# A change to a kernel

A Trainium2 kernel in Tile for eight cores. Each change is traced through the code before it is run; then its result is given, and at the end why.

## The inputs

From the reference program:

~~~python
D_MODEL = 1024
BATCH = 1
SEQ = 256
DEPTH = 1
N_ATTN_HEADS = 8
ATTN_HEAD_DIM = 64
ATTN_WIDTH = N_ATTN_HEADS * ATTN_HEAD_DIM
MOBA_BLOCK = 256
MOBA_TOPK = 3
Q_BLOCK = 128
GMLP_GROUPS = 8
GMLP_GROUP_DIM = 64
GMLP_WIDTH = GMLP_GROUPS * GMLP_GROUP_DIM
GMLP_CHUNK = 128
IN_SPLITS = (ATTN_WIDTH, 2 * ATTN_WIDTH, 3 * ATTN_WIDTH,
             3 * ATTN_WIDTH + GMLP_WIDTH, 3 * ATTN_WIDTH + 2 * GMLP_WIDTH,
             3 * ATTN_WIDTH + 2 * GMLP_WIDTH + D_MODEL)
IN_COLS = 3 * ATTN_WIDTH + 2 * GMLP_WIDTH + 2 * D_MODEL
PEER_HEADS = 8
PEER_N_KEYS = 128
PEER_N_EXPERTS = PEER_N_KEYS * PEER_N_KEYS
PEER_QUERY_DIM = 256
PEER_HALF = PEER_QUERY_DIM // 2
PEER_TOPK = 16
PEER_TOKEN_BLOCK = 128
ALPHA = float((2.0 * DEPTH) ** 0.25)
BETA = float((8.0 * DEPTH) ** -0.25)
LN_EPS = 1e-5
kernel_name = 'moba_gmlp_peer_deepnorm_adaln_block'
_drawn_inputs = setup_float32
def setup_float32(seed: int = 0) -> dict:
    key = jax.random.key(0)
    ks = jax.random.split(key, 24)
    L, D = DEPTH, D_MODEL
    nrm = lambda k, shape, s: jax.random.normal(k, shape, jnp.float32) * s
    return {
        'x': nrm(ks[0], (BATCH, SEQ, D), 1.0),
        'c': nrm(ks[1], (BATCH, D), 1.0),
        'w_cond': nrm(ks[2], (L, D, 6 * D), 0.2 * D ** -0.5),
        'b_cond': nrm(ks[3], (L, 6 * D), 0.01),
        'w_in': nrm(ks[4], (L, D, IN_COLS), D ** -0.5),
        'w_attn_up': nrm(ks[5], (L, ATTN_WIDTH, D), ATTN_WIDTH ** -0.5),
        'w_gmlp_up': nrm(ks[6], (L, GMLP_WIDTH, D), GMLP_WIDTH ** -0.5),
        'w_out': nrm(ks[7], (L, D, D), BETA * D ** -0.5),
        'sgu_ln_g': 1.0 + nrm(ks[8], (L, GMLP_GROUPS, GMLP_GROUP_DIM), 0.02),
        'sgu_ln_b': nrm(ks[9], (L, GMLP_GROUPS, GMLP_GROUP_DIM), 0.02),
        'w_spatial': nrm(ks[10], (L, GMLP_GROUPS, GMLP_CHUNK, GMLP_CHUNK), 0.5 * GMLP_CHUNK ** -0.5),
        'b_spatial': 1.0 + nrm(ks[11], (L, GMLP_GROUPS, GMLP_CHUNK), 0.02),
        'ln1_g': 1.0 + nrm(ks[12], (L, D), 0.02),
        'ln1_b': nrm(ks[13], (L, D), 0.02),
        'w_peer_q': nrm(ks[14], (L, D, PEER_HEADS * PEER_QUERY_DIM), D ** -0.5),
        'peer_sub_keys': nrm(ks[15], (L, PEER_HEADS, 2, PEER_N_KEYS, PEER_HALF), PEER_HALF ** -0.5),
        'peer_u': nrm(ks[16], (L, PEER_N_EXPERTS, D), D ** -0.5),
        'peer_v': nrm(ks[17], (L, PEER_N_EXPERTS, D), BETA),
        'ln2_g': 1.0 + nrm(ks[18], (L, D), 0.02),
        'ln2_b': nrm(ks[19], (L, D), 0.02),
    }
def setup_float32(seed=0):
    import zlib
    import numpy as np
    out = dict(_drawn_inputs(seed))
    spreads = {}
    factors = {'sgu_ln_g': 15.884,
     'sgu_ln_b': 17.181,
     'b_spatial': 3.417,
     'ln2_g': 24.55,
     'ln2_b': 23.992}
    for name, (base, spread) in spreads.items():
        noise = np.random.default_rng([zlib.crc32(name.encode()), seed]).standard_normal(out[name].shape)
        drawn = base * np.exp(spread * noise) if base else spread * noise
        out[name] = __import__('jax').numpy.asarray(drawn.astype(out[name].dtype))
    for name, factor in factors.items():
        out[name] = (out[name] * factor).astype(out[name].dtype)
    return out
def setup_inputs():
    return {k: jnp.asarray(v).astype(jnp.bfloat16) for k, v in setup_float32(0).items()}
~~~

## The kernel

This version passes the check below.

~~~python
import ml_dtypes
import numpy as np
from concourse import mybir, bass
AX = ("core_a", "core_b", "hbm")
RG = [list(range(8))]
BF = mybir.dt.bfloat16
H = mybir.dt.float16
F32 = mybir.dt.float32
I32 = mybir.dt.int32
ALU = mybir.AluOpType
ACT = mybir.ActivationFunctionType
X_AXIS = mybir.AxisListType.X
ALPHA = float(2.0 ** 0.25)
EPS = 1e-5
NC = 60
def input_shard_spec():
    return {
        "c": (None, AX),
        "w_cond": (None, AX, None),
        "w_attn_up": (None, None, AX),
        "w_gmlp_up": (None, None, AX),
        "sgu_ln_g": (None, AX, None),
        "sgu_ln_b": (None, AX, None),
        "w_spatial": (None, AX, None, None),
        "b_spatial": (None, AX, None),
        "w_out": (None, AX, None),
        "w_peer_q": (None, None, AX),
        "peer_sub_keys": (None, AX, None, None, None),
        "peer_u": (None, AX, None),
        "peer_v": (None, AX, None),
    }
def _bias():
    q = np.arange(128)
    bias = np.full((8, 128, 384), -1e30, np.float32)
    for h in range(8):
        sl = 2.0 ** -(h + 1)
        for tile, off, nk in ((0, 0, 128), (1, 128, 256)):
            t = q[:, None] + 128 * tile
            k = np.arange(nk)[None, :]
            bias[h, :, off:off + nk] = np.where(t >= k, -sl * (t - k), -1e30)
    return bias.astype(ml_dtypes.bfloat16)
def _codes():
    code = [b for b in range(16)]
    code += [a * 16 + b for a in (1, 2, 3) for b in range(8)]
    code += [a * 16 + b for a in (4, 5, 6, 7) for b in range(3)]
    code += [a * 16 for a in range(8, 16)]
    assert len(code) == NC
    need = {a * 16 + b for a in range(16) for b in range(16) if (a + 1) * (b + 1) <= 16}
    assert need <= set(code)
    return code
def _consts():
    p = np.arange(128)
    ident = np.eye(128, dtype=np.float32)
    selm = (np.arange(136)[None, :] == 7 + 8 * (p[:, None] % 16)).astype(np.float32)
    qm = np.where(p[:, None] // 8 == p[None, :] // 8, 1.0 / 1024, 0.0).astype(np.float32)
    cd = np.broadcast_to(np.array(_codes(), dtype=np.float32), (128, NC))
    f = np.concatenate([selm, qm, cd], axis=1).astype(ml_dtypes.bfloat16)
    return ident.astype(ml_dtypes.bfloat16), f
def kernel(tc, ins, outs):
    nc = tc.nc
    V, S, G, T, Y = nc.vector, nc.scalar, nc.gpsimd, nc.tensor, nc.sync
    out = outs[0]
    id_np, cf_np = _consts()
    bias_t = nc.inline_tensor(_bias(), name="alibi_bias")
    id_t = nc.inline_tensor(id_np, name="const_id")
    cf_t = nc.inline_tensor(cf_np, name="const_f")
    SYNC = mybir.DependencyInfo(mybir.DependencyClass.Sync, mybir.DependencyReason.DATA)
    def after(inst, other):
        tc.add_manual_dep(inst.ins, other.ins.name, SYNC, reason="issue order of bulk loads")
        return inst
    from contextlib import ExitStack
    with ExitStack() as es:
        P1 = es.enter_context(tc.sbuf_pool(name="persist", bufs=1))
        UR = es.enter_context(tc.sbuf_pool(name="uraw", bufs=7))
        OH = es.enter_context(tc.sbuf_pool(name="oh", bufs=2))
        PSA = es.enter_context(tc.psum_pool(name="psa", bufs=2))
        PSW = es.enter_context(tc.psum_pool(name="psw", bufs=1))
        PSU = es.enter_context(tc.psum_pool(name="psu", bufs=2))
        PSB = es.enter_context(tc.psum_pool(name="psb", bufs=3))
        def sb(name, shape, dt, tag=None):
            return P1.tile(shape, dt, name=name, tag=tag or name)
        def ps(name, shape, dt=F32):
            return PSA.tile(shape, dt, name=name, tag="psa")
        def psu(name, shape, dt=F32):
            return PSU.tile(shape, dt, name=name, tag="psu")
        def psb(name, shape, dt=F32):
            return PSB.tile(shape, dt, name=name, tag="psb")
        modp1 = sb("modp1", [128, 16], F32)
        modp2 = [sb(f"modp2{j}", [128, (8, 24)[j]], F32) for j in range(2)]
        modr1 = sb("modr1", [128, 8, 16], F32)
        modr2 = [sb(f"modr2{j}", [128, 8, (8, 24)[j]], F32) for j in range(2)]
        cat = sb("cat", [128, 256], H)
        catr = sb("catr", [128, 8, 256], H)
        mrg = sb("mrg", [128, 256], H)
        h2 = sb("h2", [128, 8, 32], H)
        h2r = sb("h2r", [128, 8, 8, 32], H)
        info = [sb(f"info{h}", [48, 128], H) for h in range(2)]
        infor = [sb(f"infor{h}", [128, 3, 16], H) for h in range(2)]
        gs = [sb("gs0", [128, 8, 16, 16], H)]
        gr = [sb(f"gr{h}", [128, 8, 16, 16], H) for h in range(2)]
        pp = [sb(f"pp{h}", [128, 1024], H) for h in range(2)]
        pr0 = gr[0][:].rearrange("p s a b -> p (s a b)")[:, 0:1024].rearrange("p (s d) -> p s d", s=8)
        pr1 = [sb(f"pr1{i}", [128, n], H) for i, n in enumerate((512, 384, 128))]
        fin = [sb(f"fin{h}", [128, 128], BF) for h in range(2)]
        finr = [sb(f"finr{h}", [64, 8, 256], BF) for h in range(2)]
        shared = [modr1, catr, h2r] + modr2 + infor + gr + pr1 + finr
        cT = sb("cT", [128, 1], BF)
        S.dma_start(out=cT[:], in_=ins["c"][0].unsqueeze(1))
        x_sb = sb("x_sb", [128, 2, 1024], BF, "xw0")
        xd = ins["x"][0]
        Y.dma_start(out=x_sb[:, 0, :], in_=xd[0:128, :])
        Y.dma_start(out=x_sb[:, 1, :], in_=xd[128:256, :])
        wc = sb("wc", [128, 6144], BF, "big")
        S.dma_start(out=wc[:, 0:2048], in_=ins["w_cond"][0][:, 0:2048])
        identb = sb("identb", [128, 128], BF)
        Y.dma_start(out=identb[:], in_=id_t[:, :])
        vrow = sb("vrow", [16, 128], BF)
        Y.dma_start(out=vrow[:], in_=ins["b_cond"][0][0:2048].rearrange("(a p) -> a p", p=128))
        pid = Y.partition_id()
        wsrc = sb("wsrc", [128, 512], H)
        V.memset(wsrc[:], 0.0)
        onesb = sb("onesb", [1, 64], BF)
        G.memset(onesb[:], 1.0)
        negh = sb("negh", [128, 2], F32)
        G.memset(negh[:], -0.5)
        epst = sb("epst", [128, 1], F32)
        G.memset(epst[:], EPS)
        onesm = sb("onesm", [128, 128], BF)
        G.memset(onesm[:], 1.0 / 1024)
        ones1 = sb("ones1", [128, 128], BF)
        G.memset(ones1[:], 1.0)
        scr = sb("scr", [128, 1], F32)
        def rsqrt(o, v, n):
            V.tensor_scalar(o, v, EPS, None, op0=ALU.add)
            G.tensor_tensor(o, o, negh[:, 0:n], op=ALU.pow)
        cc = es.enter_context(tc.collective(replica_groups=RG, shared_outs=[t[:] for t in shared], sems=24))
        sem = cc.sems
        nx = [0]
        def xchg(dst, src, **kw):
            k = nx[0]
            nx[0] += 1
            inc = cc.remote_dma_broadcast_einops(dst, src, remote_sem=sem[k], **kw)
            cc.wait_inc(sem[k], inc, acquire=[dst])
        es.enter_context(tc.manual_schedule(engines={mybir.EngineType.PE, mybir.EngineType.DVE, mybir.EngineType.Activation, mybir.EngineType.Pool, mybir.EngineType.SP}))
        S.activation(scr[:], epst[:], ACT.Gelu)
        cth = sb("cth", [128, 1], F32)
        S.activation(cth[:], cT[:], ACT.Tanh, scale=0.5)
        cs = sb("cs", [128, 1], H)
        pwm = PSW.tile([128, 512], F32, name="pwm")
        def warm(n):
            for _ in range(n):
                T.matmul(pwm[:], wsrc[:, 0:128], wsrc[:], start=True, stop=True)
        for _ in range(5):
            T.matmul(pwm[:], wsrc[:, 0:128], x_sb[:, 1, 0:512], start=True, stop=True)
        vt_ps = psu("vt_ps", [128, 16], BF)
        T.transpose(vt_ps[:], vrow[:], identb[0:16, 0:16])
        vt8 = sb("vt8", [128, 48], F32)
        vg = sb("vg", [128, 16], F32)
        win = ins["w_in"][0].rearrange("(k p) c -> p k c", p=128)
        wqk = sb("wqk", [128, 8, 128], BF, "wqkd")
        wgu = sb("wgu", [128, 8, 64], BF)
        wvg = sb("wvg", [128, 8, 128], BF, "wvg_sE")
        wga = sb("wga", [128, 8, 128], BF, "wga_gt2r")
        wgg = sb("wgg", [128, 8, 128], BF, "wgg_x1z")
        Y.dma_start(out=wvg[:, :, 0:64], in_=win[:, :, bass.ds(pid * 64 + 1024, 64)])
        Y.dma_start(out=wvg[:, :, 64:128], in_=win[:, :, bass.ds(pid * 64 + 2048, 64)])
        xn = sb("xn", [128, 2, 1024], H, "xw1")
        st = sb("st", [128, 2, 2, 6], F32)
        mv = sb("mv", [128, 2, 2], F32)
        rs = sb("rs", [128, 2], F32)
        def xstats(i):
            for j in range(2):
                V.bn_stats(st[:, i, j, :], x_sb[:, i, 512 * j:512 * j + 512])
        def xaggr(i):
            V.bn_aggr(mv[:, i, :], st[:, i].rearrange("p a b -> p (a b)"))
            rsqrt(rs[:, i:i + 1], mv[:, i, 1:2], 1)
        def xnorm(i):
            V.tensor_scalar(xn[:, i, :], x_sb[:, i, :], mv[:, i, 0:1], rs[:, i:i + 1], op0=ALU.subtract, op1=ALU.mult)
        identh = sb("identh", [128, 128], H)
        xstats(0)
        nb = sb("nb", [128, 1], F32)
        V.scalar_tensor_tensor(cs[:], cth[:], 1.0, cT[:], op0=ALU.add, op1=ALU.mult)
        xaggr(0)
        G.tensor_scalar(nb[:], mv[:, 0, 0:1], rs[:, 0:1], -1.0, op0=ALU.mult, op1=ALU.mult)
        S.activation(xn[:, 0, :], x_sb[:, 0, :], ACT.Identity, scale=rs[:, 0:1], bias=nb[:])
        xstats(1)
        V.bn_aggr(mv[:, 1, :], st[:, 1].rearrange("p a b -> p (a b)"))
        V.tensor_scalar(vt8[:, 0:16], vt_ps[:], 0.125, None, op0=ALU.mult)
        rsqrt(rs[:, 1:2], mv[:, 1, 1:2], 1)
        V.tensor_scalar(vt8[:, 8:16], vt8[:, 8:16], 0.125, None, op0=ALU.add)
        pm1 = psu("pm1", [128, 16])
        for j in range(16):
            pm1_mm = T.matmul(pm1[:, j:j + 1], wc[:, 128 * j:128 * j + 128], cs[:], start=True, stop=True)
        warm(1)
        mp1 = V.scalar_tensor_tensor(modp1[:], pm1[:], 0.5, vt8[:, 0:16], op0=ALU.mult, op1=ALU.add)
        xchg(modr1[:], modp1[:], repeat="R p f -> S p R f")
        V.tensor_copy(identh[:], identb[:])
        xnorm(1)
        Y.dma_start(out=wqk[:, :, 0:64], in_=win[:, :, bass.ds(pid * 64, 64)])
        after(Y.dma_start(out=wqk[:, :, 64:128], in_=win[:, :, bass.ds(pid * 64 + 512, 64)]), mp1)
        wsp = sb("wsp", [128, 128], BF)
        Y.dma_start(out=wsp[:], in_=ins["w_spatial"][0, 0])
        bias = sb("bias", [128, 384], BF)
        Y.dma_start(out=bias[:], in_=bias_t[bass.ds(pid, 1), :, :].rearrange("a p f -> p (a f)"))
        bsp = sb("bsp", [1, 128], BF)
        sgb = sb("sgb", [128, 2, 64], BF)
        Y.dma_start(out=bsp[:], in_=ins["b_spatial"][0])
        Y.dma_start(out=wgu[:], in_=win[:, :, bass.ds(pid * 64 + 1536, 64)])
        Y.dma_start(out=wga[:], in_=win[:, :, bass.ds(pid * 128 + 2560, 128)])
        Y.dma_start(out=sgb[:, 0, :], in_=ins["sgu_ln_g"][0].broadcast_to([128, 64]))
        Y.dma_start(out=sgb[:, 1, :], in_=ins["sgu_ln_b"][0].broadcast_to([128, 64]))
        Y.dma_start(out=wgg[:], in_=win[:, :, bass.ds(pid * 128 + 3584, 128)])
        def load_wc(j):
            return Y.dma_start(out=wc[:, 2048 + 1024 * j:3072 + 1024 * j], in_=ins["w_cond"][0][:, 2048 + 1024 * j:3072 + 1024 * j])
        load_wc(0)
        wup = sb("wup", [128, 8, 128], BF, "wup_s2")
        Y.dma_start(out=wup[0:64], in_=ins["w_attn_up"][0].rearrange("(r p) c -> p r c", p=64))
        Y.dma_start(out=wup[64:128], in_=ins["w_gmlp_up"][0].rearrange("(r p) c -> p r c", p=64))
        xo = sb("xo", [32, 1024], BF)
        Y.dma_start(out=xo[:], in_=xd[bass.ds(pid * 32, 32), :])
        vraw = sb("vraw", [128, 6, 8], BF)
        Y.dma_start(out=vraw[:, 0:4, :], in_=ins["b_cond"][0][2048:6144].rearrange("(m p k) -> p m k", m=4, k=8))
        Y.dma_start(out=vraw[:, 4, :], in_=ins["ln1_g"][0].rearrange("(p k) -> p k", k=8))
        Y.dma_start(out=vraw[:, 5, :], in_=ins["ln1_b"][0].rearrange("(p k) -> p k", k=8))
        xb = [psb("xt0", [128, 2, 256], H), psb("xt1", [128, 2, 256], H), psu("xt2", [128, 2, 256], H), psu("xt3", [128, 1, 256], H), psb("xt4", [128, 1, 256], H)]
        xt = [xb[k // 2][:, k % 2] for k in range(6)] + [xb[3][:, 0], xb[4][:, 0]]
        for i in range(2):
            for k in range(8):
                T.transpose(xt[k][:, 128 * i:128 * i + 128], xn[:, i, 128 * k:128 * k + 128], identh[:])
        wspm = sb("wspm", [128, 128], BF)
        G.affine_select(wspm[:], wsp[:], pattern=[[-1, 128]], compare_op=ALU.is_ge, fill=0.0, base=0, channel_multiplier=1)
        ms1 = sb("ms1", [128, 16], F32)
        V.tensor_reduce(ms1[:], modr1[:].rearrange("p r c -> p c r"), axis=X_AXIS, op=ALU.add)
        hT = sb("hT", [128, 8, 256], H, "hTgs")
        for k in range(8):
            if k in (0, 1, 4, 5, 6):
                V.tensor_scalar(hT[:, k, :], xt[k], ms1[:, 8 + k:9 + k], ms1[:, k:k + 1], op0=ALU.mult, op1=ALU.add)
            else:
                S.activation(hT[:, k, :], xt[k], ACT.Identity, bias=ms1[:, k:k + 1], scale=ms1[:, 8 + k:9 + k])
        pvg = ps("pvg", [128, 2, 128])
        pqk = ps("pqk", [128, 256])
        KO = (0, 2, 1, 3, 4, 5, 6, 7)
        for n, k in enumerate(KO):
            for i in range(2):
                T.matmul(pvg[:, i, :], hT[:, k, 128 * i:128 * i + 128], wvg[:, k, :], start=(n == 0 and i == 0), stop=(n == 7), skip_group_check=True)
        for n, k in enumerate(KO):
            T.matmul(pqk[:], wqk[:, k, :], hT[:, k, :], start=(n == 0), stop=(n == 7))
        def zmm(po, w, ks=range(8)):
            for k in ks:
                T.matmul(po, w[:, k, :], hT[:, k, :], start=(k == 0), stop=(k == 7))
        pS = [psb(f"pS{i}", [128, 256]) for i in range(2)]
        QT = ((0, 128), (128, 256))
        for i, (o, n) in enumerate(QT):
            T.matmul(pS[i][:, 0:n], identb[:], bias[:, o:o + n], start=True, stop=False)
        pwt = psu("pwt", [128, 128], BF)
        T.transpose(pwt[:], wspm[:], identb[:])
        pgu = psu("pgu", [128, 256])
        zmm(pgu[64:128, :], wgu, range(3))
        gv = sb("gv", [128, 2, 64], F32)
        S.activation(gv[:], pvg[:, :, 64:128], ACT.Gelu)
        S.activation(scr[:], epst[:], ACT.Exp)
        st2 = sb("st2", [128, 2, 6], F32)
        mv2 = sb("mv2", [128, 2, 2], F32)
        rs2 = sb("rs2", [128, 2], F32)
        vv = sb("vv", [128, 2, 64], H)
        vvb = sb("vvb", [128, 2, 64], H)
        for i in range(2):
            V.bn_stats(st2[:, i, :], gv[:, i, :])
        qT = sb("qT", [64, 256], H)
        kT = sb("kT", [64, 256], H)
        vsb = sb("vsb", [128, 2, 64], H)
        wspT = sb("wspT", [128, 128], BF)
        V.tensor_scalar(qT[:], pqk[0:64, :], 0.125, None, op0=ALU.mult)
        V.tensor_copy(kT[:], pqk[64:128, :])
        V.tensor_copy(vsb[:], pvg[:, :, 0:64])
        V.tensor_copy(wspT[:], pwt[:])
        for i in range(2):
            V.bn_aggr(mv2[:, i, :], st2[:, i, :])
        rsqrt(rs2[:], mv2[:, :, 1], 2)
        for i, (o, n) in enumerate(QT):
            T.matmul(pS[i][:, 0:n], qT[:, 128 * i:128 * i + 128], kT[:, 0:n], start=False, stop=True)
        zmm(pgu[64:128, :], wgu, range(3, 8))
        pr_ = sb("pr_", [128, 384], F32)
        prb = sb("prb", [128, 384], H)
        mx = sb("mx", [128, 2], F32)
        sm = sb("sm", [128, 2], F32)
        ptp = [psb(f"ptp{i}", [128, n // 128, 128], H) for i, (o, n) in enumerate(QT)]
        ptb = sb("ptb", [128, 3, 128], H)
        for i, (o, n) in enumerate(QT):
            V.tensor_reduce(mx[:, i:i + 1], pS[i][:, 0:n], axis=X_AXIS, op=ALU.max, negate=True)
            S.activation(pr_[:, o:o + n], pS[i][:, 0:n], ACT.Exp, bias=mx[:, i:i + 1], accum_out=sm[:, i:i + 1])
        S.activation(scr[:], epst[:], ACT.Gelu)
        guT = sb("guT", [128, 256], F32)
        S.activation(guT[64:128, :], pgu[64:128, :], ACT.Gelu)
        def soft(i):
            o, n = QT[i]
            V.reciprocal(sm[:, i:i + 1], sm[:, i:i + 1])
            V.tensor_scalar(prb[:, o:o + n], pr_[:, o:o + n], sm[:, i:i + 1], None, op0=ALU.mult)
            for b in range(n // 128):
                j = o // 128 + b
                T.transpose(ptp[i][:, b, :], prb[:, 128 * j:128 * j + 128], identh[:])
        sg = sb("sg", [128, 2, 256], H)
        pgate = ps("pgate", [128, 256])
        def vvn(i):
            V.tensor_scalar(vv[:, i, :], gv[:, i, :], mv2[:, i, 0:1], rs2[:, i:i + 1], op0=ALU.subtract, op1=ALU.mult)
        psv = psu("psv", [128, 256])
        for i in range(2):
            T.matmul(psv[64:128, 128 * i:128 * i + 128], onesb[:], bsp[:], start=(i == 0), stop=False, skip_group_check=True)
        zmm(pgate[:], wga, range(3))
        soft(0)
        vvn(0)
        vvn(1)
        zmm(pgate[:], wga, range(3, 8))
        soft(1)
        pgate2 = psb("pgate2", [128, 256])
        V.tensor_tensor(vv[:], vv[:], sgb[:, 0:1, :].broadcast_to([128, 2, 64]), op=ALU.mult)
        V.tensor_copy(ptb[:, 0:1], ptp[0][:])
        V.tensor_tensor(vvb[:], vv[:], sgb[:, 1:2, :].broadcast_to([128, 2, 64]), op=ALU.add)
        V.tensor_copy(ptb[:, 1:3], ptp[1][:])
        for i in range(2):
            T.matmul(psv[64:128, 128 * i:128 * i + 128], vvb[:, i, :], wspT[:], start=False, stop=(i == 1), skip_group_check=True)
        pat = ps("pat", [64, 256])
        T.matmul(pat[:, 0:128], vsb[:, 0, :], ptb[:, 0, :], start=True, stop=True)
        T.matmul(pat[:, 128:256], vsb[:, 0, :], ptb[:, 1, :], start=True, stop=False)
        T.matmul(pat[:, 128:256], vsb[:, 1, :], ptb[:, 2, :], start=False, stop=True)
        V.tensor_tensor(cat[64:128, :], psv[64:128, :], guT[64:128, :], op=ALU.mult)
        xchg(catr[64:128], cat[64:128, :], repeat="R p f -> S p R f")
        cat_s = S.copy(cat[0:64, :], pat[:])
        xchg(catr[0:64], cat[0:64, :], repeat="R p f -> S p R f")
        wout = sb("wout", [128, 1024], BF, "wv")
        after(Y.dma_start(out=wout[:], in_=ins["w_out"][0]), cat_s)
        urs = {}
        VT = ((0,), (5,), (6,), (7,), (11,), (12, 13), (14, 15))
        vset = sum(VT, ())
        u_gate = [None]
        def u_dma(**kw):
            r = Y.dma_start(**kw)
            if u_gate[0] is not None:
                after(r, u_gate[0])
            return r
        def u_load(il):
            g0 = [g for g in VT if il in g]
            n = len(g0[0]) if g0 else 1
            t = UR.tile([128, 1024], BF, name="ur", tag="ur") if n == 1 else sb("ur2", [128, 1024 * n], BF, {12: "xw1", 14: "xw0"}[il])
            if not g0:
                urs[il] = t[:]
                return Y.dma_start(out=t[:], in_=ins["peer_u"][0][128 * il:128 * il + 128, :])
            for i in range(n):
                urs[il + i] = t[:, 1024 * i:1024 * i + 1024]
            for a in range(4):
                r = u_dma(out=t[32 * a:32 * a + 32].rearrange("p (g d) -> p g d", d=256),
                                in_=ins["peer_u"][0][128 * il:128 * il + 128 * n, 256 * a:256 * a + 256].rearrange("(g j) d -> j g d", j=32))
            return r
        def u_vt(il):
            V.transpose(uT[:, il].rearrange("p k e -> p (k e)").bitcast(F32).rearrange("p (b g j) -> p b g j", b=4, g=4),
                        urs[il].bitcast(F32).rearrange("p (g i b) -> p b g i", g=4, b=4))
        def u_vtg(il):
            o = uT[:, il].rearrange("p k e -> p (k e)").bitcast(F32).rearrange("p (b g j) -> p b g j", b=4, g=4)
            i = urs[il].bitcast(F32).rearrange("p (g i b) -> p b g i", g=4, b=4)
            for b in range(4):
                V.transpose(o[:, b], i[:, b])
                yield
        def u_st(il, k):
            if il not in vset:
                return uT[:, il, k, :]
            return uT[:, il].rearrange("p k e -> p (k e)").rearrange("p (b e two) -> p b e two", b=4, two=2)[:, k // 2, :, k % 2]
        vm = vt8[:, 16:48]
        G.tensor_scalar(vm, vraw[:, 0:4, :].rearrange("p m k -> p (m k)"), 0.125, None, op0=ALU.mult)
        for lo in (0, 16):
            G.tensor_scalar(vm[:, lo:lo + (16 if lo else 8)], vm[:, lo:lo + (16 if lo else 8)], 0.125, None, op0=ALU.add)
        G.tensor_copy(vg[:], vraw[:, 4:6, :].rearrange("p m k -> p (m k)"))
        zmm(pgate2[:], wgg)
        S.activation(sg[:, 0, :], pgate[:], ACT.Tanh, scale=0.5)
        S.activation(sg[:, 1, :], pgate2[:], ACT.Tanh, scale=0.5)
        mods = sb("mods", [128, 32], F32)
        def mod_send(g):
            lo, hi = ((0, 8), (8, 32))[g]
            pm2 = (psb if g else ps)("pm2", [128, hi - lo])
            for j in range(lo, hi):
                T.matmul(pm2[:, j - lo:j - lo + 1], wc[:, 1024 * (2 + j // 8) + j % 8:1024 * (3 + j // 8):8], cs[:], start=True, stop=True)
            r = V.scalar_tensor_tensor(modp2[g][:], pm2[:], 0.5, vt8[:, 16 + lo:16 + hi], op0=ALU.mult, op1=ALU.add)
            xchg(modr2[g][:], modp2[g][:], repeat="R p f -> S p R f")
            return r
        def mod_recv(g):
            lo, hi = ((0, 8), (8, 32))[g]
            V.tensor_reduce(mods[:, lo:hi], modr2[g][:].rearrange("p r c -> p c r"), axis=X_AXIS, op=ALU.add)
        after(load_wc(1), mod_send(0))
        load_wc(2)
        load_wc(3)
        u_load(0)
        def mat(nm, col):
            m = sb(nm, [128, 8, 32], H)
            G.tensor_copy(m[:], col.unsqueeze(2).broadcast_to([128, 8, 32]))
            return m
        g1m = mat("g1m", vg[:, 0:8])
        b1m = mat("b1m", vg[:, 8:16])
        x1z = sb("x1z", [128, 8, 2, 16, 4], H, "wgg_x1z")
        G.memset(x1z[:], 0.0)
        id32 = sb("id32", [128, 64], H)
        G.tensor_tensor(id32[:], identh[:, 0:64], identh[:, 64:128], op=ALU.add)
        G.tensor_tensor(id32[:, 0:32], id32[:, 0:32], id32[:, 32:64], op=ALU.add)
        nmask = sb("nmask", [128, 2, 128], I32)
        G.iota(nmask[:], pattern=[[0, 2], [1, 128]], base=0, channel_multiplier=0)
        aidx = sb("aidx", [128, 16, 16], H)
        G.iota(aidx[:], pattern=[[1, 16], [0, 16]], base=0, channel_multiplier=0, allow_small_or_imprecise_dtypes=True)
        iotax = sb("iotax", [128, 128, 8], H)
        G.iota(iotax[:], pattern=[[1, 128], [0, 8]], base=0, channel_multiplier=0, allow_small_or_imprecise_dtypes=True)
        pxo = psu("pxo", [128, 8, 32], BF)
        for k in range(8):
            T.transpose(pxo[:, k, :], xo[:, k::8], identb[0:32, 0:32])
        xoT = sb("xoT", [128, 8, 32], H)
        S.activation(xoT[:], pxo[:], ACT.Copy, scale=ALPHA)
        S.preload_act_table_set("natural_log_exp_and_others")
        pG = psb("pG", [128, 256])
        pA = psb("pA", [128, 256])
        for r in range(8):
            T.matmul(pG[:], wup[64:128, r, :], catr[64:128, r, :], start=(r == 0), stop=(r == 7))
        for r in range(8):
            T.matmul(pA[:], wup[0:64, r, :], catr[0:64, r, :], start=(r == 0), stop=(r == 7))
        warm(2)
        m1 = sb("m1", [128, 256], H)
        m2 = sb("m2", [128, 256], H)
        V.scalar_tensor_tensor(m2[:], sg[:, 1, :], 1.0, pG[:], op0=ALU.add, op1=ALU.mult)
        V.scalar_tensor_tensor(m1[:], sg[:, 0, :], 1.0, pA[:], op0=ALU.add, op1=ALU.mult)
        V.tensor_tensor(mrg[:], m1[:], m2[:], op=ALU.add)
        mod_recv(0)
        gt1h = sb("gt1h", [128, 8], F32)
        V.tensor_scalar(gt1h[:], mods[:, 0:8], 0.5, None, op0=ALU.mult)
        po = gs[0][:].rearrange("p s a b -> p s (a b)").rearrange("p s (k t) -> p s k t", k=8)
        por = gr[1][:].rearrange("p s a b -> p s (a b)").rearrange("p s (k t) -> p s k t", k=8)
        for q in range(4):
            pop = (psb if q % 2 == 0 else ps)("pop", [128, 2, 256])
            for j in range(2):
                T.matmul(pop[:, j, :], wout[:, 2 * q + j::8], mrg[:], start=True, stop=True)
            for j in range(2):
                k = 2 * q + j
                o, i = po[:, :, k, :], pop[:, j, :].rearrange("p (s t) -> p s t", s=8)
                if q % 2 == 0:
                    V.tensor_scalar(o, i, gt1h[:, k:k + 1], None, op0=ALU.mult)
                else:
                    S.activation(o, i, ACT.Copy, scale=gt1h[:, k:k + 1])
            if q % 2:
                xchg(por[:, :, 2 * q - 2:2 * q + 2, :], po[:, :, 2 * q - 2:2 * q + 2, :], rearrange="R p S k t -> S p R k t")
        mp_op = mod_send(1)
        after(u_load(1), mp_op)
        u_load(2)
        u_load(3)
        u_load(4)
        wq = sb("wq", [128, 8, 256], BF)
        uT = sb("uT", [128, 16, 8, 128], BF)
        pts = {}
        def u_tr(il):
            pts[il] = psu("upt", [128, 8, 128], BF)
            for k in range(8):
                T.transpose(pts[il][:, k, :], urs[il][:, k::8], identb[:])
        def u_ev(il, E):
            if E == "V":
                V.tensor_copy(uT[:, il], pts[il][:])
            else:
                S.copy(uT[:, il], pts[il][:])
        u_vt(0)
        warm(1)
        pO = [psb(f"pO{g}", [128, 4, 32]) for g in range(2)]
        for g in range(2):
            T.matmul(pO[g][:], identh[:], xoT[:, 4 * g:4 * g + 4, :], start=True, stop=False)
            for r in range(8):
                T.matmul(pO[g][:], identh[:], por[:, r, 4 * g:4 * g + 4, :], start=False, stop=(r == 7))
        def bc(v, n=8):
            return v.unsqueeze(2).broadcast_to([128, n, 32])
        def bcm(v):
            return v.unsqueeze(1).broadcast_to([128, 8, 32])
        def ln_T(nm, y, o, g, b, parts, after_mm):
            sq = sb(nm + "_sq", [128, 8, 32], BF)
            pst = ps(nm + "_st", [128, 32])
            pse = ps(nm + "_se", [128, 32])
            for lo, hi in parts(sq):
                for k in range(lo, hi):
                    T.matmul(pst[:], onesm[:], y[:, k, :], start=(k == 0), stop=(k == 7))
                for k in range(lo, hi):
                    T.matmul(pse[:], onesm[:], sq[:, k, :], start=(k == 0), stop=(k == 7))
            after_mm()
            mu2 = sb(nm + "_mu2", [128, 32], F32)
            muh = sb(nm + "_muh", [128, 32], H)
            va = sb(nm + "_va", [128, 32], F32)
            rd = sb(nm + "_rd", [128, 32], H)
            t = sb(nm + "_t", [128, 8, 32], H)
            hv = (slice(0, 4), slice(4, 8))
            S.activation(mu2[:], pst[:], ACT.Square)
            V.tensor_tensor(va[:], pse[:], mu2[:], op=ALU.subtract)
            S.activation(va[:], va[:], ACT.Ln, bias=epst[:])
            S.activation(rd[:], va[:], ACT.Exp, scale=-0.5)
            V.tensor_copy(muh[:], pst[:])
            for s_ in hv:
                V.tensor_tensor(t[:, s_], y[:, s_], bcm(muh[:])[:, s_], op=ALU.subtract)
            for s_ in hv:
                V.tensor_tensor(t[:, s_], t[:, s_], g[:, s_], op=ALU.mult)
            for s_ in hv:
                V.tensor_tensor(t[:, s_], t[:, s_], bcm(rd[:])[:, s_], op=ALU.mult)
            return [V.tensor_tensor(o[:, s_], t[:, s_], b[:, s_], op=ALU.add) for s_ in hv]
        yy = sb("yy", [128, 8, 32], H)
        def y1_parts(sq):
            for g in range(2):
                sl = slice(4 * g, 4 * g + 4)
                (S.copy if g else V.tensor_copy)(yy[:, sl], pO[g][:])
                S.activation(sq[:, sl], pO[g][:], ACT.Square)
                yield 4 * g, 4 * g + 4
        def y2_parts(sq):
            for g in range(2):
                sl = slice(4 * g, 4 * g + 4)
                V.tensor_tensor(sq[:, sl], yy[:, sl], yy[:, sl], op=ALU.mult)
                yield 4 * g, 4 * g + 4
        def mid1():
            u_tr(1)
            u_tr(2)
            warm(1)
        sc2m, sh2m = sb("sc2m", [128, 8, 32], H), sb("sh2m", [128, 8, 32], H)
        gt2c = sb("gt2c", [128, 8], H)
        ln_T("l1", yy[:], yy[:], g1m[:], b1m[:], y1_parts, mid1)
        Y.dma_start(out=wq[:], in_=ins["w_peer_q"][0].rearrange("(p k) c -> p k c", k=8))
        keys = sb("keys", [128, 2, 128], BF)
        Y.dma_start(out=keys[:], in_=ins["peer_sub_keys"][0, 0].rearrange("c n h -> n c h"))
        u_load(5)
        u_ev(1, "S")
        gt2r = sb("gt2r", [128, 2, 512], H, "wga_gt2r")
        def mid2():
            mod_recv(1)
            G.tensor_copy(gt2c[:], mods[:, 24:32])
            G.tensor_copy(sc2m[:], mods[:, 16:24].unsqueeze(2).broadcast_to([128, 8, 32]))
            G.tensor_copy(sh2m[:], mods[:, 8:16].unsqueeze(2).broadcast_to([128, 8, 32]))
            for c in range(4):
                G.tensor_copy(x1z[32 * c:32 * c + 32, :, :, :, c], yy[32 * c:32 * c + 32].rearrange("p k (h t) -> p k h t", h=2))
            u_tr(3)
            for d in range(2):
                for k in range(8):
                    T.matmul(pgt[d][:, k::8], gt2c[:, k:k + 1].broadcast_to([128, 128]), identh[:, 64 * d:64 * d + 64], start=True, stop=True)
        pgt = [psb(f"pgt{d}", [128, 512]) for d in range(2)]
        h2_op = ln_T("l2", yy[:], h2[:], sc2m[:], sh2m[:], y2_parts, mid2)
        for g in range(2):
            xchg(h2r[:, :, 4 * g:4 * g + 4, :], h2[:, 4 * g:4 * g + 4, :], repeat="R p k t -> S p R k t")
        u_ev(2, "S")
        u_ev(3, "S")
        u_tr(4)
        u_ev(4, "S")
        S.activation(scr[:], epst[:], ACT.Gelu)
        pkt = ps("pkt", [128, 2, 128], BF)
        for c in range(2):
            T.transpose(pkt[:, c, :], keys[:, c, :], identb[:])
        warm(1)
        kyT = sb("kyT", [128, 2, 128], BF)
        V.tensor_copy(kyT[:], pkt[:])
        u_vt(5)
        u_gate[0] = h2_op[1]
        u_load(6)
        u_gate[0] = None
        u_load(7)
        cf = sb("cf", [128, 264 + NC], BF)
        Y.dma_start(out=cf[:], in_=cf_t[:, :])
        for il in (8, 9, 10, 11, 12):
            u_load(il)
        g2b2 = sb("g2b2", [128, 2, 128], BF)
        for j, nm in enumerate(("ln2_g", "ln2_b")):
            Y.dma_start(out=g2b2[:, j, :], in_=ins[nm][0].rearrange("(c d) -> c d", c=8).unsqueeze(0).broadcast_to([16, 8, 128]))
        u_load(14)
        vw = sb("vw", [128, 16, 1024], BF, "wv")
        vq = [(d, q) for d in range(2) for q in range(4)]
        def v_load(n, gate=None):
            for _ in range(n):
                d, q = vq.pop(0)
                x = Y.dma_start(out=vw[:, 4 * q:4 * q + 4, 512 * d:512 * d + 512],
                                in_=ins["peer_v"][0][512 * q:512 * q + 512, 512 * d:512 * d + 512].rearrange("(a p) d -> p a d", p=128))
                if gate is not None:
                    after(x, gate)
                    gate = None
        v_load(2)
        cdi = sb("cdi", [128, 2, NC], I32)
        G.tensor_copy(cdi[:], cf[:, 264:264 + NC].unsqueeze(1).broadcast_to([128, 2, NC]))
        selm = cf[:, 0:136]
        qm = sb("qm", [128, 128], F32)
        G.tensor_copy(qm[:], cf[:, 136:264])
        h2v = h2r[:].rearrange("p r k (h t) -> p k h r t", h=2)
        pqT = sb("pqT", [128, 2, 256], H)
        ga = sb("ga", [128, 16, 256], H, "big")
        def aT(il, mid=None):
            pa = psb("pa", [128, 256])
            for k in range(8):
                if k == 4 and mid:
                    mid()
                T.matmul(pa[:], u_st(il, k), h2v[:, k], start=(k == 0), stop=(k == 7))
            S.activation(ga[:, il, :], pa[:], ACT.Gelu)
        pq = [ps(f"pq{c}", [128, 256]) for c in range(2)]
        for ks, c in ((range(4), 0), (range(4), 1), (range(4, 8), 0), (range(4, 8), 1)):
                for k in ks:
                    T.matmul(pq[c][:], wq[:, k, 128 * c:128 * c + 128], h2v[:, k], start=(k == 0), stop=(k == 7))
        S.copy(pqT[:, 0, :], pq[0][:])
        S.copy(pqT[:, 1, :], pq[1][:])
        u_vt(6)
        for d in range(2):
            S.copy(gt2r[:, d, :], pgt[d][:])
        sE = sb("sE", [128, 2, 2, 128], F32, "wvg_sE")
        s2 = sb("s2", [128, 2, 2, 128], F32, "wup_s2")
        top = sb("top", [128, 2, 2, 16], F32)
        def scores():
            for i in range(2):
                pss = ps("pss", [128, 2, 128])
                for c in range(2):
                    T.matmul(pss[:, c, :], pqT[:, c, 128 * i:128 * i + 128], kyT[:, c, :], start=True, stop=True)
                V.scalar_tensor_tensor(sE[:, i].rearrange("p a b -> p (a b)").bitcast(I32), pss[:].rearrange("p a b -> p (a b)").bitcast(I32),
                                       -128, nmask[:].rearrange("p a b -> p (a b)"), op0=ALU.bitwise_and, op1=ALU.bitwise_or)
        def ut(il):
            u_tr(il)
            u_ev(il, "S")
        aT(0, scores)
        pxr = psu("pxr", [128, 256])
        for k in range(8):
            T.matmul(pxr[:, k::8], x1z[:, k].rearrange("p h t c -> p (h t c)"), id32[:, 0:32], start=True, stop=True)
        x1row = sb("x1row", [128, 256], H)
        x1w = S.activation(x1row[:], pxr[:], ACT.Copy, scale=ALPHA)
        x1r = [sb(f"x1r{h}", [128, 128], H) for h in range(2)]
        for h in range(2):
            Y.dma_start(out=x1r[h][:], in_=x1row[64 * h:64 * h + 64, :].rearrange("q (e d) -> q e d", e=2))
        aT(1)
        aT(2)
        aT(3)
        def onehot(h, t8, mid=None):
            oa = OH.tile([128, 128, 8], H, name="oa", tag="oa")
            ob = OH.tile([128, 128, 8], H, name="ob", tag="ob")
            def col(x):
                return infor[h][:, x, 8 * t8:8 * t8 + 8].unsqueeze(1).broadcast_to([128, 128, 8])
            V.tensor_tensor(oa[:], iotax[:], col(0), op=ALU.is_equal)
            if mid:
                mid()
            V.tensor_tensor(ob[:], iotax[:], col(1), op=ALU.is_equal)
            if t8 == 0:
                G.tensor_tensor(oa[:], oa[:], col(2), op=ALU.mult)
            else:
                V.tensor_tensor(oa[:], oa[:], col(2), op=ALU.mult)
            return oa, ob
        IC = [(i, c) for i in range(2) for c in range(2)]
        for i, c in IC:
            V.max(top[:, i, c, 0:8], sE[:, i, c, :])
        for i, c in IC:
            V.match_replace(s2[:, i, c, :], top[:, i, c, 0:8], sE[:, i, c, :], -3e38)
        for i, c in IC:
            V.max(top[:, i, c, 8:16], s2[:, i, c, :])
        u7 = u_vtg(7)
        next(u7)
        idi = sb("idi", [128, 2, 2, 16], I32)
        V.tensor_scalar(idi[:], top[:].bitcast(I32), 127, None, op0=ALU.bitwise_and)
        idx = [sb(f"idx{i}", [128, 2, 16, 16], H) for i in range(2)]
        for i in range(2):
            G.tensor_copy(idx[i][:], idi[:, i].unsqueeze(3).broadcast_to([128, 2, 16, 16]))
        cand = sb("cand", [128, 2, NC], F32)
        def pair(o, a0, na, nb):
            V.tensor_tensor(cand[:, :, o:o + na * nb].rearrange("p i (a b) -> p i a b", a=na),
                            top[:, :, 0, a0:a0 + na].unsqueeze(3).broadcast_to([128, 2, na, nb]),
                            top[:, :, 1, 0:nb].unsqueeze(2).broadcast_to([128, 2, na, nb]), op=ALU.add)
        pair(0, 0, 1, 16)
        pair(16, 1, 3, 8)
        pair(40, 4, 4, 3)
        pair(52, 8, 8, 1)
        next(u7)
        candf = cand[:].rearrange("p a b -> p (a b)").bitcast(I32)
        V.scalar_tensor_tensor(candf, candf, -256, cdi[:].rearrange("p a b -> p (a b)"), op0=ALU.bitwise_and, op1=ALU.bitwise_or)
        next(u7)
        best = sb("best", [128, 2, 16], F32)
        c2 = sb("c2", [128, 2, NC], F32)
        for i in range(2):
            V.max(best[:, i, 0:8], cand[:, i, :])
        for i in range(2):
            V.match_replace(c2[:, i], best[:, i, 0:8], cand[:, i, :], -3e38)
        for i in range(2):
            V.max(best[:, i, 8:16], c2[:, i])
        next(u7)
        dx = sb("dx", [128, 2, 16], F32)
        ge = sb("ge", [128, 2, 16], F32)
        zs = sb("zs", [128, 2], F32)
        V.tensor_tensor(dx[:], best[:], best[:, :, 0:1].broadcast_to([128, 2, 16]), op=ALU.subtract)
        S.activation(dx[:], dx[:], ACT.Tanh, scale=-0.5)
        abi = sb("abi", [128, 2, 2, 16], I32)
        V.tensor_scalar(abi[:, :, 1], best[:].bitcast(I32), 15, None, op0=ALU.bitwise_and)
        V.tensor_scalar(abi[:, :, 0], best[:].bitcast(I32), 4, 15, op0=ALU.logical_shift_right, op1=ALU.bitwise_and)
        abb = sb("abb", [128, 2, 2, 16], H)
        V.tensor_copy(abb[:], abi[:])
        inft = sb("inft", [128, 2, 3, 16], H)
        eq = [sb(f"eq{i}", [128, 2, 16, 16], H) for i in range(2)]
        def lookup(i):
            V.tensor_tensor(eq[i][:], abb[:, i].unsqueeze(2).broadcast_to([128, 2, 16, 16]), aidx[:].unsqueeze(1).broadcast_to([128, 2, 16, 16]), op=ALU.is_equal)
            yield
            V.tensor_tensor(eq[i][:], eq[i][:], idx[i][:], op=ALU.mult)
            yield
            V.tensor_tensor(eq[i][:, :, 0:8], eq[i][:, :, 0:8], eq[i][:, :, 8:16], op=ALU.add)
            yield
            V.tensor_tensor(eq[i][:, :, 0:4], eq[i][:, :, 0:4], eq[i][:, :, 4:8], op=ALU.add)
            yield
            V.tensor_tensor(eq[i][:, :, 0:2], eq[i][:, :, 0:2], eq[i][:, :, 2:4], op=ALU.add)
            yield
            V.tensor_tensor(inft[:, i, 0:2], eq[i][:, :, 0], eq[i][:, :, 1], op=ALU.add)
        def weights():
            V.tensor_scalar(ge[:], dx[:], 1.0, None, op0=ALU.add)
            yield
            V.reciprocal(ge[:], ge[:])
            yield
            V.tensor_scalar(ge[:], ge[:], 2.0, -1.0, op0=ALU.mult, op1=ALU.add)
            yield
            V.tensor_reduce(zs[:], ge[:], axis=X_AXIS, op=ALU.add)
            yield
            V.reciprocal(zs[:], zs[:])
            yield
            V.tensor_tensor(inft[:, :, 2, :], ge[:], zs[:].unsqueeze(2).broadcast_to([128, 2, 16]), op=ALU.mult)
        def weave(*gens):
            gens = list(gens)
            while gens:
                for g in list(gens):
                    try:
                        next(g)
                    except StopIteration:
                        gens.remove(g)
        def send_info(i):
            pin = ps("pin", [48, 128], H)
            T.transpose(pin[:], inft[:, i].rearrange("p a b -> p (a b)"), identh[:])
            r = V.tensor_copy(info[i][:], pin[:])
            xchg(infor[i][:], info[i][:], rearrange="R (x k) (S t) -> S (R k) x t", sizes={"x": 3, "k": 16})
            return r
        ut(8)
        aT(4)
        aT(5)
        ut(9)
        ut(10)
        weave(lookup(0), weights())
        info_op = []
        aT(6, lambda: info_op.append(send_info(0)))
        v_load(1, info_op[0])
        weave(lookup(1), u_vtg(11))
        aT(7)
        aT(8)
        o0 = [onehot(0, 0, lambda: info_op.append(send_info(1)))]
        v_load(2, info_op[1])
        aT(9)
        aT(10)
        aT(11)
        gs_op = [None]
        def gmat(h, t8, o, ev="SS"):
            oa, ob = o
            for b in range(2):
                pg = (psu if b else ps)("pg", [128, 4, 128])
                for q in range(4):
                    T.matmul(pg[:, q, :], ob[:, :, 4 * b + q], oa[:, :, 4 * b + q], start=True, stop=True)
                t0 = 8 * t8 + 4 * b
                gs_op[0] = (S.copy if ev[b] == "S" else V.tensor_copy)(gs[h][:, :, :, t0:t0 + 4].rearrange("p s i t -> p (s i) t"), pg[:].rearrange("p t i -> p i t"))
        gav = ga[:].rearrange("p i (h r t) -> p i h r t", h=2, r=8)
        W = [sb(f"W{h}", [128, 16, 8, 16], H, f"xw{h}") for h in range(2)]
        def wmul(h, i4s=range(4)):
            for i4 in i4s:
                V.tensor_tensor(W[h][:, 4 * i4:4 * i4 + 4], gav[:, 4 * i4:4 * i4 + 4, h], gr[h][:, :, 4 * i4:4 * i4 + 4, :].rearrange("p r i t -> p i r t"), op=ALU.mult)
        gs.append(sb("gs1", [128, 8, 16, 16], H, "hTgs"))
        o0.append(onehot(0, 1))
        u_vt(12)
        u_vt(13)
        gmat(0, 1, o0[1])
        gmat(0, 0, o0[0], "VS")
        xchg(gr[0][:], gs[0][:], rearrange="R p S i t -> S p R i t")
        v_load(3, gs_op[0])
        u_vt(14)
        u_vt(15)
        for il in range(12, 15):
            aT(il)
        o1 = [onehot(1, 0)]
        wmul(0, range(3))
        aT(15)
        wmul(0, [3])
        o1.append(onehot(1, 1))
        S.preload_act_table_set("natural_log_exp_and_others")
        def v_mm(h, lo, n, mid=None, at=12):
            pv = psb("pv", [128, n])
            for il in range(16):
                if mid and il == at:
                    mid()
                T.matmul(pv[:], W[h][:, il].rearrange("p r t -> p (r t)"), vw[:, il, lo:lo + n], start=(il == 0), stop=(il == 15))
            return pv
        def v_out(h, lo, n, pv, dst=None):
            V.tensor_tensor(pp[h][:, lo:lo + n], pv[:], gt2r[:].rearrange("p d o -> p (d o)")[:, lo:lo + n], op=ALU.mult)
            if dst is not None:
                xchg(dst[:], pp[h][:, lo:lo + n], rearrange="R (S t) d -> S (R t) d")
        epsr = sb("epsr", [1, 130], F32)
        G.memset(epsr[:], EPS)
        G.memset(epsr[:, 128:129], 0.0)
        G.memset(epsr[:, 129:130], 1.0)
        ov = out[0].flatten().rearrange("(r h q d) -> h q r d", r=8, h=2, q=64)
        class Finish:
            def __init__(self, h):
                self.h = h
                self.mv = sb(f"mv3{h}", [128, 2], F32)
                if h == 0:
                    y = sb("y0", [128, 128], F32)
                    V.tensor_reduce(y[:], pr0.rearrange("q r d -> q d r"), axis=X_AXIS, op=ALU.add)
                    V.tensor_tensor(y[:], y[:], x1r[0][:], op=ALU.add)
                    self.tiles = [y, y]
                    return
                self.tiles = [psu("pf", [128, 128]), psb("pf2", [128, 128])]
                for o in self.tiles:
                    T.matmul(o[:], identh[:], x1r[1][:], start=True, stop=False)
            def sel(self, c, src):
                for o in self.tiles:
                    T.matmul(o[:], selm[:, 7 - c:135 - c], src, start=False, stop=(c == 7))
            def stats(self):
                h = self.h
                junk = sb(f"junk{h}", [128, 128], BF)
                S.activation(junk[:], self.tiles[1][:], ACT.Square, accum_out=self.mv[:, 1:2])
                V.tensor_reduce(self.mv[:, 0:1], self.tiles[0][:], axis=X_AXIS, op=ALU.add)
            def mm(self):
                self.pms = ps("pms", [128, 2])
                T.matmul(self.pms[:], epsr[:, 0:128], epsr[:, 128:130], start=True, stop=False)
                T.matmul(self.pms[:], qm[:], self.mv[:], start=False, stop=True)
            def end(self):
                h, pf, pms = self.h, self.tiles[0], self.pms
                msq = sb(f"msq{h}", [128, 1], F32)
                nv = sb(f"nv{h}", [128, 1], F32)
                mt = sb(f"mt{h}", [128, 2], F32)
                V.tensor_copy(mt[:], pms[:])
                S.activation(msq[:], mt[:, 0:1], ACT.Square)
                S.activation(nv[:], msq[:], ACT.Ln, bias=mt[:, 1:2], scale=-1.0)
                S.activation(nv[:], nv[:], ACT.Exp, scale=-0.5)
                yn = sb(f"yn{h}", [128, 128], F32)
                V.scalar_tensor_tensor(yn[:], pf[:], mt[:, 0:1], g2b2[:, 0, :], op0=ALU.subtract, op1=ALU.mult)
                V.scalar_tensor_tensor(fin[h][:], yn[:], nv[:], g2b2[:, 1, :], op0=ALU.mult, op1=ALU.add)
                for q in self.parts():
                    xchg(finr[h][q].rearrange("q r (e d) -> q r e d", e=2), fin[h][2 * q.start:2 * q.stop], repeat="R (q e) d -> S q R e d", sizes={"e": 2})
            def parts(self):
                return [slice(0, 32), slice(32, 64)] if self.h else [slice(0, 64)]
            def store(self):
                h = self.h
                for q, E in zip(self.parts(), (Y, S)):
                    E.dma_start(out=ov[h][q], in_=finr[h][q])
        def gmat1():
            gmat(1, 0, o1[0])
            gmat(1, 1, o1[1])
            xchg(gr[1][:], gs[1][:], rearrange="R p S i t -> S p R i t")
        v_out(0, 0, 512, v_mm(0, 0, 512, gmat1))
        wmul(1)
        v_out(0, 512, 512, v_mm(0, 512, 512))
        xchg(pr0[:], pp[0][:], rearrange="R (S t) (c d) -> S (t c) R d", sizes={"c": 8})
        f0 = Finish(0)
        f0.stats()
        v_out(1, 0, 512, v_mm(1, 0, 512), pr1[0])
        p = v_mm(1, 512, 384, f0.mm, 8)
        f0.end()
        v_out(1, 512, 384, p, pr1[1])
        p = v_mm(1, 896, 128)
        f1 = Finish(1)
        for c in range(4):
            f1.sel(c, pr1[0][:, 128 * c:128 * c + 128])
        for c in range(3):
            f1.sel(4 + c, pr1[1][:, 128 * c:128 * c + 128])
        v_out(1, 896, 128, p, pr1[2])
        f0.store()
        f1.sel(7, pr1[2][:])
        f1.stats()
        f1.mm()
        f1.end()
        f1.store()
~~~

## The check

Each version is built for the chip and then run in the instruction-level simulator with its race detector on. The run must end, and the outputs must be finite and agree with the reference within bounds. A version can fail by a data race, a semaphore race, a deadlock, NaN or inf, wrong values, a read of memory that it has not written, or a refusal by the build. The simulator fills memory that was never written with NaN and refuses most reads of bytes that still belong to an earlier tile. Tile gives a tile its slot at its first write; tiles of one tag take their slots in the order in which the code first writes them, while other ready work may be reordered; a deadlock over slots is found when the kernel is built.

## Change 1, to the kernel above

~~~diff
--- before.py
+++ after.py
@@ -571,7 +571,7 @@
                 if gate is not None:
                     after(x, gate)
                     gate = None
-        v_load(2)
+        v_load(1)
         cdi = sb("cdi", [128, 2, NC], I32)
         G.tensor_copy(cdi[:], cf[:, 264:264 + NC].unsqueeze(1).broadcast_to([128, 2, NC]))
         selm = cf[:, 0:136]
~~~

### Trace

1. The diff has one hunk. `v_load(2)`, the ungated call after `u_load(14)`, becomes `v_load(1)`. It touches the list `vq`, the tile `vw` (tag `"wv"`, [128, 16, 1024] BF), the DMAs from `peer_v` on the SP queue, and which quarter each later gated call loads. No shape, pool, PSUM bank or exchange semaphore is edited.

2. What does the list hold? `vq = [(d, q) for d in range(2) for q in range(4)]` gives eight entries in order: (0,0), (0,1), (0,2), (0,3), (1,0), (1,1), (1,2), (1,3). Each trip does `d, q = vq.pop(0)` and writes `vw[:, 4 * q:4 * q + 4, 512 * d:512 * d + 512]`, which is four blocks by 512 columns. Eight trips cover 16 blocks by 1024 columns exactly.

3. How many trips run? The calls are `v_load(2)`, `v_load(1, info_op[0])`, `v_load(2, info_op[1])` and `v_load(3, gs_op[0])`, which total 8 before the change. After it the first is 1, so the total is 1 + 1 + 2 + 3 = 7. No other call to `v_load` appears, and no code drains the rest of `vq`.

4. Contents by call after the change:
   - Ungated: (0,0), blocks 0-3, columns 0-511.
   - Gated on `info_op[0]`: (0,1), blocks 4-7, columns 0-511.
   - Gated on `info_op[1]`: (0,2) and (0,3), blocks 8-15, columns 0-511.
   - Gated on `gs_op[0]`: (1,0), (1,1), (1,2), blocks 0-11, columns 512-1023.

   Entry (1,3) stays in the list. No pop meets an empty list, so tracing the Python raises nothing here.

5. Do the shifted gates form a cycle? The gates are DVE copies in `send_info` and the last evacuation in `gmat`, all issued before their loads and depending on no `vw` read. The first consumer, `v_mm(0, 0, 512, gmat1)`, comes after all four calls. SP issues one DMA fewer and nothing waits for that DMA by name. The deadlock question closes on these dependencies.

6. Is the first product sound? `v_mm(0, 0, 512)` reads `vw[:, il, 0:512]` for il = 0, 8 and 15. These are written by (0,0), (0,2) and (0,3), and blocks 4-7 by (0,1), so every block of the low half has a writer before the read. `v_out(0, 0, 512, ...)` therefore receives defined data.

7. Is the second product sound? `v_mm(0, 512, 512)` executes `T.matmul(pv[:], W[h][:, il]..., vw[:, il, lo:lo + n], ...)` with lo = 512. At il = 0, (1,0) wrote the operand. At il = 11, (1,2) wrote it. At il = 12, the operand is `vw[:, 12, 512:1024]`, which needs (1,3). No instruction writes it, and blocks 13, 14 and 15 have the same gap.

8. Could an earlier tenant have filled those bytes? Tag `"wv"` is shared with `wout`, [128, 1024] BF, 2048 bytes per partition. The slot takes the larger size, 16 * 1024 * 2 = 32768 bytes. `wout` fills bytes 0-2047 only. The first missing bytes start at 12 * 2048 + 1024 = 25600, and the last end at 32768. They lie outside `wout`, and the persistent slot has no other tenant under this tag. The bytes were never written by anyone, so the simulator's fill there is NaN.

9. What follows from the read? TensorE adds products into PSUM, so a NaN moving operand at il = 12 would spoil every column of `pv`. `v_out(0, 512, 512, ...)` would carry it into `pp[0]`, then through the exchange to `pr0`, `Finish(0)` and the output. For h = 1, `v_mm(1, 512, 384)` and `v_mm(1, 896, 128)` read the same missing blocks. The NaN is a consequence; the read of unwritten SBUF comes first.

10. Weighing: the gap is certain on every schedule, since no ordering supplies a write that is never issued. No race arises from it, because there is no second access to conflict with. The two candidate labels are the read of unwritten memory and the NaN it yields. The earliest event is the matmul at il = 12 of `v_mm(0, 512, 512)` reading 1024 bytes per partition with no writer. The forecast is a failure as a read of never-written memory, with NaN in the output as its near alternative.

Verdict before the run: it reads memory that it has not written, or goes out of bounds (chance of passing: 2 in 100).

### Result

The version read memory that it had not written, or went out of bounds.

~~~text
concourse.bass_interp.WorkerFailure: Worker process crashed during simulation: 1 (exit code 1), 2 (exit code 1), 3 (exit code 1), 4 (exit code 1), 5 (exit code 1), 6 (exit code 1), 7 (exit code 1), 8 (exit code 1)
Worker 1 raised RuntimeError: Attempt to read data for sbuf tensor vw_798 (id: 137) accessed memory that's uninitialized
(The other workers' errors are in this exception's `raised`, and on stderr.)
~~~

## Trying a fix

Steps 3 to 8 of the trace already found this fault: seven pops leave entry (1,3) in `vq`, so blocks 12-15, columns 512-1023 of `vw` have no writer. The message names `vw_798` as uninitialized. The repair must supply an eighth load while the ungated call stays at one.

~~~diff
--- before.py
+++ after.py
@@ -760,5 +760,5 @@
         gmat(0, 0, o0[0], "VS")
         xchg(gr[0][:], gs[0][:], rearrange="R p S i t -> S p R i t")
-        v_load(3, gs_op[0])
+        v_load(4, gs_op[0])
         u_vt(14)
         u_vt(15)
~~~

The calls now pop 1 + 1 + 2 + 4 = 8 entries, so every quarter of both halves is written, and the list is never popped when empty. Entries (1,0) to (1,3) load behind `gs_op[0]`, and the low half is complete before them. The gate depends on no `vw` read, so no cycle arises. No space or semaphore is added. The remaining risk is a fault that the early stop hid, which seems small, since only load timing differs from the passing kernel. Chance of passing: 95 in 100.

The patched version passed the check.

The run confirms that the eighth load cures the fault; the patched version was not run on a chip. It keeps the single ungated load. Against the kernel before the change, three loads are issued behind a later gate: (0,1) behind `info_op[0]`, (0,2) behind `info_op[1]` and (1,0) behind `gs_op[0]`; (1,3) stays in the call gated on `gs_op[0]`. "The low half is complete before them" is false: those loads are issued earlier, but no gate waits for their completion. `v_load(2, info_op[0])` would also restore eight (not run).

## Why change 1 failed

The rule that decides the case is that a matmul's read of never-written SBUF is refused in the simulator; it comes from the check and the message. Before the change the counts 2 + 1 + 2 + 3 emptied the list of eight, which protected the readers. By the code, a chip would be harmed too: the matmuls would multiply whatever SBUF held there in place of rows 1536-2047 of `peer_v`, columns 512-1023, giving wrong sums (not run).

The trace in hindsight. The forecast was right. Steps 3 and 7 decided it and hold: the count of pops, then the reader of the piece left over. The result settles the order weighed in step 10: the simulator refused the read itself, so the NaN path of step 9 was never reached. Step 8's claim that no other tile fills those bytes rests on the printed tags and fits the message. The message does not name the instruction, so the matmul at il = 12 of `v_mm(0, 512, 512)` is the likely first reader.

To carry over. When a change alters the count given to a helper that pops work from a shared list, add up the counts of all its calls against the list's length, then find which reader uses the piece left over.
